# A change to a kernel

A Trainium2 kernel in raw Bass. Each change is traced through the code before it is run; then its result is given, and at the end why.

## The inputs

From the reference program:

~~~python
D_MODEL = 1024
BATCH = 1
SEQ = 1024
DEPTH = 1
DEC_BATCH = 8
DEC_SEQ = 8
PAST_LEN = 2048
PAGE_SIZE = 128
N_HEADS = 8
HEAD_DIM = 64
N_KV_HEADS = 2
GROUP = N_HEADS // N_KV_HEADS
ATTN_WIDTH = N_HEADS * HEAD_DIM
KV_WIDTH = N_KV_HEADS * HEAD_DIM
WINDOW = 128
BLOCK = WINDOW
POOL_WIDTH = D_MODEL // 2
POOL_WINDOWS = (2, 4, 8, 16)
N_POOL_GROUPS = len(POOL_WINDOWS)
POOL_GROUP_WIDTH = POOL_WIDTH // N_POOL_GROUPS
POOL_STATE = max(POOL_WINDOWS) - 1
D_FF = 4 * D_MODEL
N_BUCKETS = 32
MAX_DISTANCE = 128
RMS_EPS = 1e-6
NEG_INF = -1e30
IN_WIDTH = ATTN_WIDTH + 2 * KV_WIDTH + POOL_WIDTH + 2 * D_MODEL
SPLITS = (ATTN_WIDTH, ATTN_WIDTH + KV_WIDTH, ATTN_WIDTH + 2 * KV_WIDTH,
          ATTN_WIDTH + 2 * KV_WIDTH + POOL_WIDTH,
          ATTN_WIDTH + 2 * KV_WIDTH + POOL_WIDTH + D_MODEL)
kernel_name = "hybrid_swa_sink_pool_gated_decode_step"
_drawn_inputs = setup_inputs
def setup_inputs(seed: int = 0) -> dict:
    key = jax.random.key(seed)
    ks = jax.random.split(key, 24)
    nrm = lambda k, shape, s: jax.random.normal(k, shape, jnp.float32) * s
    n_pages = PAST_LEN // PAGE_SIZE
    del n_pages
    return {
        "x_prompt": nrm(ks[0], (BATCH, SEQ, D_MODEL), 1.0),
        "x_sample": nrm(ks[1], (DEC_BATCH, DEC_SEQ, D_MODEL), 1.0),
        "cache_k_win": nrm(ks[2], (DEPTH, DEC_BATCH, WINDOW, N_KV_HEADS, HEAD_DIM), 1.0),
        "cache_v_win": nrm(ks[3], (DEPTH, DEC_BATCH, WINDOW, N_KV_HEADS, HEAD_DIM), 1.0),
        "state_pool": nrm(ks[4], (DEPTH, DEC_BATCH, POOL_STATE, POOL_WIDTH), 1.0),
        "norm_pre_mix": 1.0 + nrm(ks[5], (DEPTH, D_MODEL), 0.05),
        "norm_post_mix": 1.0 + nrm(ks[6], (DEPTH, D_MODEL), 0.05),
        "norm_pre_mlp": 1.0 + nrm(ks[7], (DEPTH, D_MODEL), 0.05),
        "norm_post_mlp": 1.0 + nrm(ks[8], (DEPTH, D_MODEL), 0.05),
        "w_in": nrm(ks[9], (DEPTH, D_MODEL, IN_WIDTH), D_MODEL ** -0.5),
        "b_in": nrm(ks[10], (DEPTH, IN_WIDTH), 0.02),
        "attn_sinks": nrm(ks[11], (DEPTH, N_HEADS), 0.5),
        "rel_bias_table": nrm(ks[12], (N_BUCKETS, N_HEADS), 0.5),
        "w_attn_up": nrm(ks[13], (DEPTH, ATTN_WIDTH, D_MODEL), ATTN_WIDTH ** -0.5),
        "w_pool_grp": nrm(ks[14], (DEPTH, N_POOL_GROUPS, POOL_GROUP_WIDTH, POOL_GROUP_WIDTH), POOL_GROUP_WIDTH ** -0.5),
        "pool_scale": 1.0 + nrm(ks[15], (DEPTH, POOL_WIDTH), 0.1),
        "w_pool_up": nrm(ks[16], (DEPTH, POOL_WIDTH, D_MODEL), POOL_WIDTH ** -0.5),
        "w_out": nrm(ks[17], (DEPTH, D_MODEL, D_MODEL), D_MODEL ** -0.5),
        "w_mlp_up": nrm(ks[18], (DEPTH, D_MODEL, D_FF), D_MODEL ** -0.5),
        "w_mlp_down": nrm(ks[19], (DEPTH, D_FF, D_MODEL), D_FF ** -0.5),
    }
def setup_inputs(seed=0):
    import zlib
    import numpy as np
    out = dict(_drawn_inputs(seed))
    spreads = {}
    factors = {'b_in': 2.69, 'attn_sinks': 8.0}
    for name, (base, spread) in spreads.items():
        noise = np.random.default_rng([zlib.crc32(name.encode()), seed]).standard_normal(out[name].shape)
        drawn = base * np.exp(spread * noise) if base else spread * noise
        out[name] = __import__('jax').numpy.asarray(drawn.astype(out[name].dtype))
    for name, factor in factors.items():
        out[name] = (out[name] * factor).astype(out[name].dtype)
    return out
~~~

## The kernel

This version passes the check below. Parts that the changes do not touch are left out, as marked.

~~~python
import math
from contextlib import ExitStack
import numpy as np
import concourse.bass as bass
from concourse import mybir
D = 1024
SEQ = 1024
NB_DEC, T_DEC = 8, 8
SROWS = NB_DEC * T_DEC
ROWS = SEQ + SROWS
P = 128
KD = D // P
HEADS, HD, KVH = 8, 64, 2
# ... lines 14 to 16 left out
WIN = 128
PW = D // 2
PT_ = PW // P
PSTATE = 15
DFF = 4 * D
BUCKETS, MAXD = 32, 128
# ... lines 23 to 28 left out
NC_ = len(CH)
NBLK = SEQ // P
RT = NBLK + 1
KXW = WIN + T_DEC
FB = 4
NFB = DFF // (FB * P)
FY = 3 * P
SCALE = HD ** -0.5
U_K, U_V, U_Q, U_UP = 0, 1, 2, 6
U_D = 10
# ... lines 39 to 45 left out
G_M = G_E + 3 * KD
UP_G, DOWN_G = 3 * FB, 3 * KD
N_GROUPS = G_M + (UP_G + DOWN_G) * NFB
# ... lines 49 to 76 left out
FREED = []
# ... lines 78 to 101 left out
YCH = [(0, 512), (512, 384), (896, ROWS - 896)]
A_UNITS = 4 * GRP + 1
A_STEPS = A_UNITS + 3
FILL = NC_ * (U_D - U_Q - 1)
assert FILL == A_STEPS + 1
def filler(i):
    return U_Q + 1 + i // NC_, i % NC_
def build(nc, I, O):
# ... lines 110 to 112 left out
    with ctx:
# ... lines 114 to 120 left out
        CON = A3 + 8704
# ... lines 122 to 138 left out
        bias = at("bias", [P, HEADS, 2 * WIN], A1)
# ... lines 140 to 162 left out
        zz = at("zz", [P, 2, PT_, ROWS], R32, f32r)
        sga = at("sga", [P, ROWS], A3)
        sgp = at("sgp", [P, ROWS], A3 + T)
        mix = at("mix", [P, KD, ROWS], R16)
        hh = at("hh", [P, KD, ROWS], R16)
        wo = at("wo", [P, KD, 2, D], R24, f32r)
        xre = at("xre", [P, KD, ROWS], XN)
# ... lines 170 to 175 left out
        acc = at("acc", [P, KD, ROWS], R24)
        ff = at("ff", [P, 2, FB, ROWS], R32, f32r)
        xw = at("xw", [P, 2, 2, D], XN, f32r)
        yrow = at("yrow", [P, RT, D], XN + 16384)
        sqy = [at(f"sqy{i}", [P, 512], XN + 53248 + 2048 * i) for i in range(2)]
        ssy = at("ssy", [P, 512], XN + 57344)
        rsy = at("rsy", [P, 512], XN + 59392)
        ident = at("ident", [P, P], CON)
        ones = at("ones", [P, P], CON + 512)
        vec = at("vec", [P, 64], CON + 1024)
        sink = at("sink", [P, HEADS], CON + 1280)
        V_G1, V_G2, V_G3, V_PS, V_EPS = 34, 42, 50, 58, 62
        eps = vec[:, V_EPS:V_EPS + 1]
        raw = at("raw", [P, 2, D], RING)
        wr = at("wr", [P, 2, 2, D], RING + 8192, f32r)
        ps = ctx.enter_context(nc.psum_tensor("ps", [P, 8, 512], f32))
        bias_dram = nc.dram_tensor("bias_by_distance", [HEADS, FY], f32).ap()
        def sem(name):
            return ctx.enter_context(nc.semaphore(name))
        raw_in = [sem(f"raw_in{i}") for i in range(2)]
        w_hi, w_lo, done = sem("w_hi"), sem("w_lo"), sem("group_done")
        freed = {"A": sem("freed_by_scalar"), "D": sem("freed_by_vector")}
        x_in = [sem(f"x_in{i}") for i in range(RT)]
        gbc_in, vec_in, tab_in, kc_in, st_in = (sem(n) for n in ("gbc_in", "vec_in", "tab_in", "kc_in", "st_in"))
        late_in, src_in, rev_in, brow_out = (sem(n) for n in ("late_in", "src_in", "rev_in", "brow_out"))
        eps_set, ident_set, zeroed, consts = (sem(n) for n in ("eps_set", "ident_set", "zeroed", "consts"))
        x_ss, x_sd, x_rs, x_n, x_t, x_hi, x_lo = (sem("x_" + n) for n in ("ss", "sd", "rs", "n", "t", "hi", "lo"))
        vec_t, vec_r, brow_p, brow_r = (sem(n) for n in ("vec_t", "vec_r", "brow_p", "brow_r"))
        kc_t, kc_r, st_t, st_r = (sem(n) for n in ("kc_t", "kc_r", "st_t", "st_r"))
        sb_p, sb_r, bias_p, bias_r, pads = (sem(n) for n in ("sb_p", "sb_r", "bias_p", "bias_r", "pads"))
        v_t, v_r, vn_r, ko_r, kf_r, in_hi = (sem(n) for n in ("v_t", "v_r", "vn_r", "ko_r", "kf_r", "in_hi"))
        qk, s_free, stats, dvs, expd = (sem(n) for n in ("qk", "s_free", "stats", "dvs", "expd"))
        pt_t, pt_a, pt_d, pv = (sem(n) for n in ("pt_t", "pt_a", "pt_d", "pv"))
        o_norm, o_t, o_hi, o_lo = (sem(n) for n in ("o_norm", "o_t", "o_hi", "o_lo"))
        pl, pooled, st_o, st_or, z_hi = (sem(n) for n in ("pool_steps", "pooled", "st_o", "st_or", "z_hi"))
        mixed, m_hi, m_lo, e_sq, e_add = (sem(n) for n in ("mixed", "m_hi", "m_lo", "e_sq", "e_add"))
        n_sum, n_sd, n_rs, n_t, n_h, n_sq, n_add = (sem("n_" + n) for n in ("sum", "sd", "rs", "t", "h", "sq", "add"))
        n2_t, n2_hi, n2_lo, xr_in, xr_t = (sem(n) for n in ("n2_t", "n2_hi", "n2_lo", "xr_in", "xr_t"))
# ... lines 214 to 219 stand in the diff
            return g % 2 if g < G_GATE0 else g % 4
        def before_in_bank(g):
            q = g - 1
            while q >= 0 and bank_of(q) != bank_of(g):
                q -= 1
            return q
# ... lines 226 to 259 left out
        def ycs(c):
            return slice(YCH[c][0], YCH[c][0] + YCH[c][1])
        def cs(c):
            return slice(CH[c][0], CH[c][0] + CH[c][1])
        MAIN = [(j, c) for j in range(FB) for c in range(NC_)]
        EARLY = [o[1:] for o in BLOCK0[2 * FB:2 * FB + 3]]
        DOWN = [(m, c) for m in range(KD) for c in range(NC_)]
        def place(m):
            return (m + KD - 2) % KD
# ... lines 269 to 279 stand in the diff
            return bank_of(g_up(blk if isinstance(blk, int) else 1, j, c))
        def bank_down(blk, m, c):
            return bank_of(g_down(blk if isinstance(blk, int) else 1, m, c))
        def vcol(n):
            return {U_K: GRP, U_V: GRP + 1}.get(n, n - U_Q if n < U_UP else n)
        MX, MM, NM, DD, ES, LL, RR = range(7)
# ... lines 286 to 291 left out
        def o_place(u, part, half):
            if u < A_UNITS - 1:
                c0 = (2 * (u % 4) + half) * P
                return qo[:, part, u // 4, c0:c0 + P], ps[:, 7, half * P:(half + 1) * P]
            c0 = SEQ + half * 4 * T_DEC
            dst = qo[:, part, :, c0:c0 + 4 * T_DEC].rearrange("p i (b t) -> p i b t", t=T_DEC)
            src = ps[:, 7, half * P:(half + 1) * P].rearrange("p (b i t) -> p i b t", b=4, i=GRP)
            return dst, src
        @block.sync
        def _(sp):
            def unit(n, s):
                sp.dma_start(raw[:, s, :], I["weights"][n]).then_inc(raw_in[s], 16)
            def x_load(r):
                if r < NBLK:
                    sp.dma_start(xrow[:, r, :], I["x_prompt"][0, r * P:(r + 1) * P, :]).then_inc(x_in[r], 16)
                else:
                    sp.dma_start(xrow_s[:, :], I["x_sample"].rearrange("b t n -> (b t) n")).then_inc(x_in[r], 16)
            x_load(0)
            sp.dma_start(gbc[:, :], I["norm_pre_mix"].to_broadcast([P, D])).then_inc(gbc_in, 16)
            sp.dma_start(vecrow[:, :], I["vectors"]).then_inc(vec_in, 16)
            x_load(1)
            sp.dma_start(table[:, :], I["rel_bias_table"]).then_inc(tab_in, 16)
            sp.dma_start(onehot[:, :], I["bucket_onehot"]).then_inc(tab_in, 16)
# ... lines 315 to 317 left out
            sp.dma_start(kcache[:, :, :], I["cache_k_win"][0].rearrange("b s g d -> s b (g d)")).then_inc(kc_in, 16)
            x_load(4)
            unit(U_V, 1)
            sp.dma_start(state_in[:, :], I["state_pool"][0].rearrange("b s n -> (b s) n")).then_inc(st_in, 16)
            for r in range(5, RT):
                x_load(r)
            with sp.Fori(1, N_UNITS // 2) as pair:
                for s in range(2):
# ... lines 326 to 333 stand in the diff
                    sp.dma_start(O["y_sample"].rearrange("b t n -> (b t) n"), yrow[0:SROWS, r, :]).then_inc(y_out, 16)
            sp.wait_ge(y_out, 16 * RT)
        @block.gpsimd
        def _(pool):
            pool.memset(eps, EPS).then_inc(eps_set, 1)
            pool.memset(ident[:, :], 0.0).then_inc(zeroed, 1)
# ... lines 340 to 344 left out
            pool.memset(ones[:, :], 1.0).then_inc(consts, 1)
# ... lines 346 to 373 left out
            pool.memset(upp[:, :, 0:PSTATE], 0.0).then_inc(pads, 1)
# ... lines 375 to 397 left out
            pool.wait_ge(pads, 1)
            EXT = PSTATE + T_DEC
            row = [lambda a, n, q=pool_s[i]: q[:, a:a + n] for i in range(2)]
            per_seq = [lambda a, n, q=pool_s[i]: q[:, 0:NB_DEC * EXT].rearrange("p (b s) -> p b s", s=EXT)[:, :, a:a + n]
                       for i in range(2)]
            for t in range(PT_):
                w = 2 ** (t + 1)
                for c, (c0, width) in enumerate(CH):
                    width = min(width, SEQ - c0)
                    pool.wait_ge(freed["A"], FREED[g_in(U_UP + t, c)][1])
# ... lines 408 to 463 left out
        def _(act):
            def split(n):
# ... lines 466 to 468 left out
                act.activation(slot(n)[0], raw[:, n % 2, :], ACT.Copy).then_inc(w_hi, 1)
            def x_stats(r):
# ... lines 471 to 476 left out
                act.activation(rs[0:n, r:r + 1], ss[0:n, r:r + 1], ACT.Sqrt, bias=eps[0:n], scale=1.0 / D).then_inc(x_sd, 1)
            def x_high(r):
# ... lines 479 to 481 left out
                act.activation(xn[:, 0, :, r * P:r * P + n], src[:, :, 0:n], ACT.Copy).then_inc(x_hi, 1)
            def in_group(n, c):
                g = g_in(n, c)
                c0, w = CH[c]
                b = vec[:, vcol(n):vcol(n) + 1]
                act.wait_ge(done, g + 1)
                src = ps[:, bank_of(g), 0:w]
                if n == U_V:
                    act.activation(vT[:, cs(c)], src, ACT.Identity, bias=b).then_inc(freed["A"], 1)
                elif n >= U_UP:
                    t = n - U_UP
                    np_ = min(w, SEQ - c0)
                    one = act.activation(upp[:, t, PSTATE + c0:PSTATE + c0 + np_], src[:, 0:np_], ACT.Identity, bias=b)
                    if w > np_:
                        one = act.activation(ups[:, t, :, PSTATE:],
                                             src[:, np_:w].rearrange("p (b s) -> p b s", s=T_DEC), ACT.Identity, bias=b)
                    one.then_inc(freed["A"], 1)
                else:
                    dst = kk[:, 0, cs(c)] if n == U_K else qo[:, 0, n - U_Q, cs(c)]
                    act.activation(dst, src, ACT.Identity, bias=b).then_inc(in_hi, 1)
            act.wait_ge(eps_set, 1)
            act.activation(rs[:, 0:1], eps, ACT.Sqrt).then_inc(x_sd, 1)
# ... lines 504 to 516 left out
            act.activation(kxT[:, :, 0:WIN], ps[:, 6:8, :].rearrange("p a (b n) -> p (a b) n", n=P), ACT.Copy)\
# ... lines 518 to 522 left out
            in_group(U_K, 0)
            x_high(5)
            x_stats(7)
            in_group(U_V, 0)
# ... lines 527 to 529 left out
            in_group(U_K, 1)
            x_high(8)
            in_group(U_V, 1)
            in_group(U_K, 2)
            split(U_Q)
            in_group(U_V, 2)
            in_group(U_Q, 0)
            split(U_Q + 1)
            act.wait_ge(v_t, 1)
            act.activation(vnew[:, :, :], ps[0:T_DEC, 6:8, :].rearrange("p a (b n) -> p (a b) n", n=P), ACT.Copy)\
                .then_inc(vn_r, 1)
            act.activation(kout[:, 0, :], ps[:, 4, 0:P], ACT.Copy).then_inc(ko_r, 1)
            act.activation(kout[0:SROWS, 1, :], ps[0:SROWS, 4, P:2 * P], ACT.Copy).then_inc(ko_r, 1)
            in_group(U_Q, 1)
            act.wait_ge(bias_p, 1)
            act.activation(bias[:, :, :], ps[:, 4:8, :].rearrange("p a (b n) -> p (a b) n", n=2 * WIN), ACT.Copy)\
                .then_inc(bias_r, 1)
            in_group(U_Q, 2)
            in_group(*filler(0))
            split(U_Q + 2)
            for s in range(A_STEPS):
                u = s - 3
                if 0 <= u < A_UNITS:
                    act.wait_ge(o_t, u + 1)
                    for half in range(2):
                        dst, src = o_place(u, 0, half)
                        act.activation(dst, src, ACT.Copy).then_inc(o_hi, 1)
                u = s
                if u < A_UNITS:
                    act.wait_ge(stats, u + 1)
                    act.activation(stat[:, ES, u % 4, :], stat[:, DD, u % 4, :], ACT.Exp, scale=SCALE)
                    for x in range(4):
                        k0, kw = keys(u, x)
                        p_ = pr[:, u % 2, x, k0:k0 + kw]
# ... lines 564 to 580 stand in the diff
                g = g_gate(j, x, c)
                act.wait_ge(done, g + 1)
                if j:
                    act.wait_ge(mixed, 3 * (j - 1) + c + 1)
                act.activation((sga, sgp)[x][:, cs(c)], ps[:, bank_of(g), 0:CH[c][1]], ACT.Sigmoid,
                               bias=vec[:, 10 + KD * x + j:11 + KD * x + j]).then_inc(freed["A"], 1)
# ... lines 587 to 593 left out
            act.activation(stout[0:PSTATE, 0, :], ps[0:PSTATE, 6, :], ACT.Copy).then_inc(st_or, 1)
            act.activation(stout[0:SROWS, 1, :], ps[0:SROWS, 7, :], ACT.Copy).then_inc(st_or, 1)
            for t in range(PT_):
                for c in range(NC_):
                    g = G_GRP + NC_ * t + c
                    act.wait_ge(done, g + 1)
                    act.activation(zz[:, 0, t, cs(c)], ps[:, bank_of(g), 0:CH[c][1]], ACT.Copy,
                                   scale=vec[:, V_PS + t:V_PS + t + 1]).then_inc(z_hi, 1)
# ... lines 602 to 609 left out
            for c in range(NC_):
                act.wait_ge(mixed, 3 * (KD - 1))
                act.activation(xn[:, 0, 0:KD - 1, cs(c)], mix[:, 0:KD - 1, cs(c)], ACT.Copy).then_inc(m_hi, 1)
# ... lines 613 to 617 left out
                act.activation(xn[:, 0, KD - 1, cs(c)], mix[:, KD - 1, cs(c)], ACT.Copy).then_inc(m_hi, 1)
            def product_square(c, m, src):
                total, square, w = (ssa, sqa, CH[c][1]) if c < NC_ else (ssy, sqy, YCH[c - NC_][1])
                if m == 0 and c:
                    act.wait_ge(n_sum, 2 * c - 1 if c <= NC_ else NC_ + c)
                if m >= 3:
                    act.wait_ge(e_add, 7 * c + m - 2)
                dst = total if m == 0 else square[m % 2]
                act.activation(dst[:, 0:w], src, ACT.Square).then_inc(e_sq, 1)
            def root(s, w, dst=rstd):
                act.wait_ge(n_sum, s + 1)
                act.activation(dst[:, 0:w], ps[:, 4, 0:w], ACT.Sqrt, bias=eps, scale=1.0 / D).then_inc(n_sd, 1)
            def norm_part(c, m):
# ... lines 631 to 633 left out
                elif m <= 4:
                    for k in (2 * m - 2, 2 * m - 1):
# ... lines 636 to 642 left out
                        act.activation((ssb if k == 0 else sqb[k % 2])[:, 0:w], hh[:, k, cs(c)], ACT.Square).then_inc(n_sq, 1)
                elif m == 5:
                    root(2 * c + 1, w)
                else:
                    for k in range(4 * (m - 6), 4 * (m - 5)):
                        act.wait_ge(n2_t, KD * c + k + 1)
                        act.activation(xn[:, 0, k, cs(c)], sqb[k % 2][:, 0:w], ACT.Copy).then_inc(n2_hi, 1)
            def hidden(blk, j, c):
# ... lines 651 to 653 left out
                if isinstance(blk, int) and e < 2:
                    act.wait_ge(e_add, 7 * NC_)
                else:
                    act.wait_ge(f_lo, e - 1)
                act.activation(f, ps[:, bank_up(blk, j, c), 0:w], ACT.Relu).then_inc(freed["A"], 1)
                act.wait_ge(freed["A"], per_block(lambda b: FREED[g_up(b, j, c)][1], blk))
                act.activation(f, f, ACT.Square).then_inc(f_sq, 1)
                act.wait_ge(f_sq, e + 1)
                act.activation(ff[:, 0, j, cs(c)], f, ACT.Copy).then_inc(f_hi, 1)
            def split_mlp(blk, x):
# ... lines 664 to 666 left out
                act.activation(wr[:, n % 2, 0, :], raw[:, n % 2, :], ACT.Copy).then_inc(w_hi, 1)
# ... lines 668 to 676 left out
            for st in range(NC_ + 1):
                for m in range(KD):
                    if st < NC_:
                        g = G_E + KD * st + m
                        act.wait_ge(done, g + 1)
                        product_square(st, m, ps[:, bank_of(g), 0:CH[st][1]])
                        act.activation(hh[:, m, cs(st)], ps[:, bank_of(g), 0:CH[st][1]], ACT.Copy).then_inc(freed["A"], 1)
# ... lines 684 to 709 left out
                    act.wait_ge(done, per_block(lambda b: G_M + 36 * b + UP_G + 6 * (x - 5) + 1, blk))
                    split_mlp(blk, x) if x < 8 else split_mlp(blk + 1, 0)
            with act.Fori(1, LAST) as blk:
                mlp_block(blk)
            for j, c in MAIN:
                hidden(LAST, j, c)
# ... lines 716 to 741 stand in the diff
                        y_part(st - 1, m)
        @block.vector
        def _(dve):
            def lo(n):
                dve.wait_ge(w_hi, n + 1)
                hi_, lo_ = slot(n)
# ... lines 748 to 753 left out
            def x_scale(r):
# ... lines 755 to 759 left out
                dve.scalar_tensor_tensor(out=x, in0=x, scalar=rs[0:n, r:r + 1], in1=gbc[0:n, :],
                                         op0=ALU.mult, op1=ALU.mult).then_inc(x_n, 1)
            def x_low(r):
                n = P if r < NBLK else SROWS
                dve.wait_ge(x_hi, r + 1)
                src = ps[:, 2 + 2 * (r % 2):4 + 2 * (r % 2), :].rearrange("p a (k n) -> p (a k) n", n=P)
                dve.tensor_tensor(xn[:, 1, :, r * P:r * P + n], src[:, :, 0:n],
                                  xn[:, 0, :, r * P:r * P + n].bitcast(f32), ALU.subtract).then_inc(x_lo, 1)
            his = [0]
            def in_group(n, c):
                g = g_in(n, c)
                w = CH[c][1]
                b = vec[:, vcol(n):vcol(n) + 1]
                if n == U_V or n >= U_UP:
                    return
                his[0] += 1
                dve.wait_ge(in_hi, his[0])
                src = ps[:, bank_of(g), 0:w]
                dst = kk if n == U_K else qo[:, :, n - U_Q, :]
                if c == NC_ - 1:
                    new = src[:, w - SROWS:w]
                    if n == U_K:
                        dve.tensor_scalar(kf[:, :], src[:, w - SROWS - WIN:w], b, None, ALU.add).then_inc(kf_r, 1)
                        dve.wait_ge(kc_r, 1)
                        dve.tensor_scalar(kxT[:, :, WIN:], new.rearrange("p (b s) -> p b s", s=T_DEC), b, None, ALU.add)
                    else:
                        dve.tensor_scalar(qs[:, :, n - U_Q, :], new.rearrange("p (b s) -> p b s", s=T_DEC), b, None, ALU.add)
                dve.scalar_tensor_tensor(out=dst[:, 1, cs(c)], in0=src, scalar=b, in1=dst[:, 0, cs(c)].bitcast(f32),
                                         op0=ALU.add, op1=ALU.subtract).then_inc(freed["D"], 1)
# ... lines 789 to 791 left out
            x_low(0)
            dve.wait_ge(vec_t, 1)
            dve.tensor_copy(vec[:, 0:62], ps[:, 6, 0:62]).then_inc(vec_r, 1)
            x_scale(2)
            lo(U_K)
            dve.wait_ge(brow_p, 1)
# ... lines 798 to 805 stand in the diff
            x_low(3)
            x_scale(6)
            x_low(4)
            in_group(U_K, 0)
            dve.wait_ge(st_t, 1)
            dve.tensor_copy(ups[:, :, :, 0:PSTATE],
                            ps[:, 6, 0:PT_ * NB_DEC * PSTATE].rearrange("p (t b s) -> p t b s", t=PT_, b=NB_DEC))\
                .then_inc(st_r, 1)
            x_low(5)
            x_scale(7)
            x_low(6)
            x_scale(8)
            x_low(7)
            in_group(U_K, 1)
            x_low(8)
            in_group(U_K, 2)
            lo(U_Q)
            in_group(U_Q, 0)
# ... lines 824 to 826 left out
            in_group(U_Q, 1)
            dve.wait_ge(sb_p, 1)
            chained(dve.tensor_copy(bias_s[:, :, :], ps[:, 3, 0:KVH * (KXW + 1)].rearrange("p (g n) -> p g n", g=KVH)))
            dve.tensor_scalar(bias_s[:, :, KXW:], bias_s[:, :, KXW:], 1.0 / SCALE, None, ALU.mult)
            chained(dve.tensor_scalar(sink[:, :], sink[:, :], 1.0 / SCALE, None, ALU.mult))
            in_group(U_Q, 2)
            in_group(*filler(0))
            lo(U_Q + 2)
            for s in range(A_STEPS):
                u = s
                if u < A_UNITS:
# ... lines 838 to 842 left out
                    for x in range(4):
                        k0, kw = keys(u, x)
                        bi = bias_s[:, x // 2, 0:KXW] if u == A_UNITS - 1 else bias[:, GRP * (x // 2) + u // 4, k0:k0 + kw]
                        one = dve.tensor_tensor_reduce(out=pr[:, u % 2, x, k0:k0 + kw], in0=scores(x)[:, k0:k0 + kw],
                                                       in1=bi, scale=1.0, scalar=-3e38, op0=ALU.add, op1=ALU.max,
                                                       accum_out=stat[:, MX, u % 4, x:x + 1])
                    one.then_inc(s_free, 1)
# ... lines 850 to 854 left out
                    v4 = lambda row: stat[:, row, u % 4, :].rearrange("p (g b) -> p g b", g=KVH)
                    chained(dve.tensor_tensor(v4(MM), v4(MX), sk, ALU.max))
                    dve.tensor_tensor(v4(DD), sk, v4(MM), ALU.subtract)
                    dve.tensor_scalar(stat[:, NM, u % 4, :], stat[:, MM, u % 4, :], -SCALE, None, ALU.mult).then_inc(stats, 1)
                u = s - 2
                if 0 <= u < A_UNITS:
                    dve.wait_ge(expd, u + 1)
                    chained(dve.tensor_tensor(stat[:, RR, u % 4, :], stat[:, LL, u % 4, :], stat[:, ES, u % 4, :], ALU.add))
# ... lines 863 to 866 left out
                    dve.tensor_tensor(orow[:, :, :, :].rearrange("p b g d -> p g b d"),
                                      ps[:, 6, 0:4 * HD].rearrange("p (g b d) -> p g b d", g=KVH, d=HD),
                                      stat[:, RR, u % 4, :].rearrange("p (g b) -> p g b", g=KVH).unsqueeze(3)
                                      .to_broadcast([P, KVH, 2, HD]), ALU.mult).then_inc(o_norm, 1)
                u = s - 3
                if 0 <= u < A_UNITS:
                    dve.wait_ge(o_hi, 2 * u + 2)
# ... lines 874 to 888 stand in the diff
            lo(U_D + 2)
            for t in range(PT_):
                for c in range(NC_):
                    g = G_GRP + NC_ * t + c
                    dve.wait_ge(z_hi, NC_ * t + c + 1)
                    dve.scalar_tensor_tensor(out=zz[:, 1, t, cs(c)], in0=ps[:, bank_of(g), 0:CH[c][1]],
                                             scalar=vec[:, V_PS + t:V_PS + t + 1], in1=zz[:, 0, t, cs(c)].bitcast(f32),
                                             op0=ALU.mult, op1=ALU.subtract).then_inc(freed["D"], 1)
            def mix_part(j, c, x):
# ... lines 898 to 900 left out
                dve.wait_ge(freed["A"], FREED[g_gate(j, x, c)][1])
                dve.tensor_tensor(gate, ps[:, bank_of(g), 0:w], gate, ALU.mult).then_inc(freed["D"], 1)
                if x:
                    dve.wait_ge(freed["D"], FREED[g][1])
                    dve.tensor_tensor(mix[:, j, cs(c)], sga[:, cs(c)], gate, ALU.add).then_inc(mixed, 1)
# ... lines 906 to 924 left out
            def invert(s, w, r=rstd):
                dve.wait_ge(n_sd, s + 1)
                dve.reciprocal(r[:, 0:w], r[:, 0:w]).then_inc(n_rs, 1)
                dve.wait_ge(n_rs, s + 1)
            def norm_part(c, m):
                w = CH[c][1]
                if m == 0:
                    invert(2 * c, w)
                elif m <= 4:
                    for k in (2 * m - 2, 2 * m - 1):
                        h = hh[:, k, cs(c)]
                        dve.scalar_tensor_tensor(out=h, in0=h, scalar=vec[:, V_G1 + k:V_G1 + k + 1], in1=rstd[:, 0:w],
                                                 op0=ALU.mult, op1=ALU.mult).then_inc(n_t, 1)
                    for k in (2 * m - 2, 2 * m - 1):
                        h = hh[:, k, cs(c)]
                        dve.wait_ge(n_t, KD * c + k + 1)
                        dve.wait_ge(xr_t, KD * c + k + 1)
                        dve.tensor_tensor(h, h, ps[:, 5 + k % 2, 0:w], ALU.add).then_inc(n_h, 1)
                elif m == 5:
                    invert(2 * c + 1, w)
                else:
                    for k0 in (4 * (m - 6), 4 * (m - 6) + 2):
                        for k in (k0, k0 + 1):
                            if k >= 2:
                                dve.wait_ge(n2_lo, KD * c + k - 1)
                            dve.scalar_tensor_tensor(out=sqb[k % 2][:, 0:w], in0=hh[:, k, cs(c)],
                                                     scalar=vec[:, V_G2 + k:V_G2 + k + 1], in1=rstd[:, 0:w],
                                                     op0=ALU.mult, op1=ALU.mult).then_inc(n2_t, 1)
# ... lines 953 to 966 left out
            def gather(blk, m, c):
                g, w = g_down(blk, m, c), (YCH if is_block(blk, LAST) else CH)[c][1]
                dve.wait_ge(done, g + 1)
                src = ps[:, bank_down(blk, m, c), 0:w]
                a = acc[:, place(m), ycs(c) if is_block(blk, LAST) else cs(c)]
                if is_block(blk, 0):
                    dve.tensor_copy(a, src).then_inc(freed["D"], 1)
                else:
                    dve.tensor_tensor(a, a, src, ALU.add).then_inc(freed["D"], 1)
            for st in range(NC_ + 1):
                for m in range(KD):
                    if st and m == 0:
                        dve.wait_ge(freed["A"], FREED[G_E + KD * st - 1][1])
# ... lines 980 to 1014 left out
            with dve.Fori(1, LAST) as blk:
                mlp_block(blk)
            for j, c in MAIN:
                hidden_low(LAST, j, c)
                if c == 0:
# ... lines 1020 to 1026 stand in the diff
                    for k in (2 * i + 1, 2 * i):
                        a = acc[:, place(k), ycs(c)]
                        one = dve.scalar_tensor_tensor(out=a, in0=a, scalar=vec[:, V_G3 + k:V_G3 + k + 1],
                                                       in1=rsy[:, 0:YCH[c][1]], op0=ALU.mult, op1=ALU.mult)
                        one.then_inc(y_t, 1)
# ... lines 1032 to 1043 stand in the diff
                        gather(LAST, m, st)
                    if st == 0 and m in (0, 1):
                        lo(U_LASTD + 2 + m)
                    if st:
                        y_part(st - 1, m)
        @block.tensor
        def _(pe):
            def need(n):
                pe.wait_ge(w_lo, n + 1)
            def bank_free(g):
                q = before_in_bank(g)
                if q >= 0:
                    pe.wait_ge(freed[FREED[q][0]], FREED[q][1])
            def products(out, terms, inc):
                last = len(terms) - 1
                for i, ((wh, wl), (rh, rl)) in enumerate(terms):
                    pe.matmul(out, wh, rh, start=(i == 0), stop=False)
                    pe.matmul(out, wh, rl, start=False, stop=False)
                    mm = pe.matmul(out, wl, rh, start=False, stop=(i == last))
                if inc:
                    mm.then_inc(done, 1)
# ... lines 1065 to 1072 left out
            def turn(out, src, n=P):
                return pe.transpose(out, src, ident[0:n, 0:n])
            def x_turn(r):
# ... lines 1076 to 1079 left out
                for k in range(KD):
                    src = xrow[:, r, k * P:(k + 1) * P] if r < NBLK else xrow_s[:, k * P:(k + 1) * P]
                    mm = turn(ps[:, 2 + 2 * (r % 2) + k // 4, (k % 4) * P:(k % 4) * P + n], src, n)
                mm.then_inc(x_t, 1)
# ... lines 1084 to 1086 left out
            turn(ps[:, 6, 0:62], vecrow[:, :], 62).then_inc(vec_t, 1)
# ... lines 1088 to 1094 left out
            for b in range(NB_DEC):
                mm = turn(ps[:, 6 + b // 4, (b % 4) * P:(b % 4 + 1) * P], kcache[:, b, :])
            mm.then_inc(kc_t, 1)
            def kv_group(n, c):
                need(n)
                pe.wait_ge(x_lo, min(3 * c + 3, RT))
# ... lines 1101 to 1106 left out
            for t in range(PT_):
                ns = NB_DEC * PSTATE
                mm = turn(ps[:, 6, t * ns:(t + 1) * ns], state_in[:, t * P:(t + 1) * P], ns)
            mm.then_inc(st_t, 1)
# ... lines 1111 to 1121 left out
            pe.wait_ge(freed["A"], FREED[g_in(U_V, 2)][1])
            pe.wait_ge(st_r, 1)
            pe.wait_ge(x_lo, RT)
# ... lines 1125 to 1130 left out
            turn(ps[0:SROWS, 4, P:2 * P], kf[:, WIN:]).then_inc(v_t, 1)
# ... lines 1132 to 1137 left out
            for i in range(4):
                mm = pe.matmul(ps[:, 4 + i, :], anti[:, :], bias_rev[:, 2 * i:2 * i + 2, :], start=True, stop=True)
# ... lines 1140 to 1143 left out
            def score_products(u):
# ... lines 1145 to 1148 left out
                if u < A_UNITS - 1:
                    if u % 4 == 0:
                        pe.wait_ge(freed["D"], FREED[g_in(U_Q + u // 4, 2)][1])
                    for x in (0, 2, 1, 3):
# ... lines 1153 to 1160 left out
                        mm = pe.matmul(out, q_[1], k_[0], start=False, stop=True)
                else:
                    for b in range(NB_DEC):
                        for g in range(KVH):
                            lane, part = slice(g * HD, (g + 1) * HD), slice(32 * (b % 4), 32 * (b % 4) + 32)
                            mm = pe.matmul(scores(2 * g + b // 4)[part, 0:KXW], qs[lane, b, :, :].rearrange("p i t -> p (i t)"),
                                           kxT[lane, b, :], start=True, stop=True)
                mm.then_inc(qk, 1)
            def turn_probs(u):
# ... lines 1170 to 1175 left out
                for x in range(4):
                    k0, kw = keys(u, x)
                    for h in range(2):
# ... lines 1179 to 1181 left out
                        mm = turn(ps[0:n, 4 + x // 2, ((2 * x + h) % 4) * P:((2 * x + h) % 4 + 1) * P],
                                  pr[:, u % 2, x, a:a + n])
                mm.then_inc(pt_t, 1)
            def weigh_values(u):
# ... lines 1186 to 1189 left out
                if u < A_UNITS - 1:
                    for x in range(4):
                        g, b = x // 2, 2 * (u % 4) + x % 2
                        for h in range(2):
                            if b + h:
                                mm = pe.matmul(ps[:, 6, x * HD:(x + 1) * HD], pt[:, 2 * x + h, :],
                                               vr[:, b - 1 + h, g * HD:(g + 1) * HD],
                                               start=(h == 0 or b == 0), stop=(h == 1))
                else:
                    pe.wait_ge(late_in, 16 * 3)
                    for b in range(NB_DEC):
                        for g in range(KVH):
# ... lines 1202 to 1204 left out
                            mm = pe.matmul(out, pt[0:T_DEC, 2 * x + 1, part], vnew[:, b, g * HD:(g + 1) * HD],
                                           start=False, stop=True)
                mm.then_inc(pv, 1)
            def turn_outputs(u):
# ... lines 1209 to 1211 left out
                for half in range(2):
                    mm = turn(ps[:, 7, half * P:(half + 1) * P], orow[:, half, :, :].rearrange("p g d -> p (g d)"))
# ... lines 1214 to 1241 left out
            for t in range(PT_):
                mm = turn(ps[0:SROWS, 7, t * P:(t + 1) * P], tails[:, t, PSTATE:])
            mm.then_inc(st_o, 1)
            for t in range(PT_):
                for c in range(NC_):
# ... lines 1247 to 1250 left out
                    mm = pe.matmul(ps[:, bank_of(g), 0:np_], wgrp[:, t, :], upp[:, t, c0:c0 + np_],
                                   start=True, stop=True)
                    if w > np_:
                        mm = pe.matmul(ps[:, bank_of(g), np_:w], wgrp[:, t, :], ups[:, t, :, PSTATE:], start=True, stop=True)
# ... lines 1255 to 1267 left out
            def feature_sum(s, src, w):
                if s:
                    pe.wait_ge(n_sd, s)
                pe.matmul(ps[:, 4, 0:w], ones[:, :], src[:, 0:w], start=True, stop=True).then_inc(n_sum, 1)
            def x_again(c, m):
                c0, w = CH[c]
                if 1 <= m <= 4:
                    for k in (2 * m - 2, 2 * m - 1):
                        if k == 0:
                            pe.wait_ge(xr_in, 16 * min(3 * c + 3, RT))
                        if KD * c + k >= 2:
                            pe.wait_ge(n_h, KD * c + k - 1)
                        for r in range((w + P - 1) // P):
                            n = min(P, w - r * P)
                            src = xre[:, k, c0 + r * P:c0 + r * P + P] if n == P else xre_s[:, k, :]
                            mm = turn(ps[:, 5 + k % 2, r * P:r * P + n], src, n)
                        mm.then_inc(xr_t, 1)
            def norm_sums(c, m):
                if m == 0:
                    pe.wait_ge(e_add, 7 * (c + 1))
# ... lines 1288 to 1291 left out
            def up_group(blk, j, c, n):
# ... lines 1293 to 1296 left out
                else:
                    q1 = before_in_bank(g_up(1, j, c))
                    assert FREED[q1][0] == FREED[before_in_bank(g_up(2, j, c))][0]
                    pe.wait_ge(freed[FREED[q1][0]], per_block(lambda b: FREED[before_in_bank(g_up(b, j, c))][1], blk))
# ... lines 1301 to 1303 left out
            def down_group(blk, m, c, n):
                g = g_down(blk, m, c)
                col, w = (ycs(c), YCH[c][1]) if is_block(blk, LAST) else (cs(c), CH[c][1])
# ... lines 1307 to 1309 left out
                else:
                    q1 = before_in_bank(g_down(1, m, c))
                    pe.wait_ge(freed[FREED[q1][0]], per_block(lambda b: FREED[before_in_bank(g_down(b, m, c))][1], blk))
# ... lines 1313 to 1357 left out
                        pe.wait_ge(f_lo, e_up(blk, FB - 1, c) + 1)
                    down_group(blk, m, c, U_M + FB + m // 2)
            with pe.Fori(1, LAST) as blk:
                mlp_block(blk)
            for j, c in MAIN:
                n = U_M + 8 * LAST + j
# ... lines 1364 to 1395 stand in the diff
                        n = U_LASTD + m // 2
                        if st == 0 and m % 2 == 0:
                            need(n)
# ... lines 1399 to 1404 stand in the diff
    half = BUCKETS // 2
    out = np.zeros((BUCKETS, WIN), np.float32)
    for n in range(WIN):
        d = WIN - 1 - n
        b = d if d < half else min(BUCKETS - 1, half + int(math.log(d / half) / math.log(MAXD / half) * (BUCKETS - half)))
# ... lines 1410 to 1450 left out
def kernel(**inputs):
# ... lines 1452 to 1459 left out
    given.update(weights=weight_units(x), vectors=vector_rows(x), sink_rows=_np.ascontiguousarray(sink_rows(x)),
# ... lines 1461 to 1469 left out
~~~

## The check

Each version is built for the chip and then run in the instruction-level simulator with its race detector on. The run must end, and the outputs must be finite and agree with the reference within bounds. A version can fail by a data race, a semaphore race, a deadlock, NaN or inf, wrong values, a read of memory that it has not written, or a refusal by the build. The simulator fills memory that was never written with NaN and refuses most reads of bytes that still belong to an earlier tile. The race detector takes semaphore waits and drains, with what follows from them, as order. Queue order serves between TensorE's matmuls and transposes, except in the row-tile case below; on another engine it does not order a compute instruction's write after an earlier compute instruction's read, whatever the distance. It also counts as data races, when nothing orders them, two engines on one PSUM bank and 32-partition quadrant, reads included; two matmuls from different row tiles of one tiling mode into one bank and quadrant; and two Pool instructions in which different Q7 cores both read or both write the same 16 partitions, the cores being counted from each operand's start partition. A wait on an engine's compute instruction covers its earlier compute instructions. Most reads of SBUF or PSUM bytes last written under another tensor's name are refused, padding included.

## Change 1, to the kernel above

~~~diff
--- before.py
+++ after.py
@@ -214,6 +214,7 @@
         f_sq, f_hi, f_lo = sem("f_sq"), sem("f_hi"), sem("f_lo")
         y_t, y_h, y_hp, y_p = (sem(n) for n in ("y_t", "y_h_vector", "y_h_pool", "y_p"))
         y_r = [sem(f"y_read{half}") for half in range(2)]
+        hr_p, hr_r, y_g, y_e, y_last = (sem(n) for n in ("h_rows_turned", "h_rows_read", "y_gained", "y_end_turned", "y_last"))
         y_out, moved_out, rows_out, state_out = (sem(n) for n in ("y_out", "moved_out", "rows_out", "state_out"))
         block = ctx.enter_context(nc.Block())
         def bank_of(g):
@@ -269,11 +270,10 @@
         DOWN0 = [o[1:] for o in BLOCK0[UP_G + 3:]]
         U_LASTD = U_M + 8 * LAST + FB
         STAGE3 = [(j, c) for c in range(2) for j in range(FB)]
-        Y_AT = {(2, 2): [0], (2, 4): [1], (2, 6): [2], (2, 7): [3], (3, 1): [4], (3, 2): [5], (3, 3): [6], (3, 7): [7, 8]}
+        Y_AT = {(2, 2): [0], (2, 4): [1], (2, 6): [2], (2, 7): [3], (3, 0): [4], (3, 1): [5], (3, 2): [6]}
+        Y_END = (RT - 2, RT - 1)
         Y_PAIR = {(1, 2): (0, 0), (1, 4): (0, 1), (1, 6): (0, 2), (2, 0): (0, 3)}
-        Y_PAIR.update({(c + 1, 2 + i): (c, i) for c in (1, 2) for i in range(KD // 2)})
-        def y_turned(r, half):
-            return 2 * r + half + 1 if r < RT - 2 else 2 * (RT - 2) + 2 * half + (r - RT + 2) + 1
+        Y_PAIR.update({(2, 2 + i): (1, i) for i in range(KD // 2)})
         def y_chunk(r):
             return max(c for c in range(NC_) if YCH[c][0] <= r * P)
         def bank_up(blk, j, c):
@@ -326,8 +326,11 @@
                     sp.wait_ge(w_lo, pair * 2 + (s - 1))
                     unit(pair * 2 + s, s)
             for r in range(RT):
-                for half in range(2):
-                    sp.wait_ge(y_r[half], r + 1)
+                if r in Y_END:
+                    sp.wait_ge(y_last, r - Y_END[0] + 1)
+                else:
+                    for half in range(2):
+                        sp.wait_ge(y_r[half], r + 1)
                 if r < NBLK:
                     sp.dma_start(O["y_prompt"][0, r * P:(r + 1) * P, :], yrow[:, r, :]).then_inc(y_out, 16)
                 else:
@@ -564,17 +567,17 @@
                         one = act.activation(p_, p_, ACT.Exp, bias=stat[:, NM, u % 4, x:x + 1], scale=SCALE,
                                              accum_out=stat[:, LL, u % 4, x:x + 1])
                     one.then_inc(expd, 1)
-                if s + 1 < FILL:
-                    n, c = filler(s + 1)
-                    if n == U_UP and c == 0:
-                        act.wait_ge(pads, 1)
-                    in_group(n, c)
                 u = s - 1
                 if 0 <= u < A_UNITS:
                     act.wait_ge(pt_t, u + 1)
                     if u:
                         act.wait_ge(pv, u)
                     act.activation(pt[:, 0:4, :], ps[:, 4, :].rearrange("p (b n) -> p b n", n=P), ACT.Copy).then_inc(pt_a, 1)
+                if s + 1 < FILL:
+                    n, c = filler(s + 1)
+                    if n == U_UP and c == 0:
+                        act.wait_ge(pads, 1)
+                    in_group(n, c)
                 if s + 1 < FILL and c == 0:
                     split(n + 1)
             def gate(j, x, c):
@@ -716,26 +719,38 @@
                 if c == 0:
                     split(U_M + 8 * LAST + j + 1)
             def y_part(c, m):
-                if m == 1:
+                if m == 1 and c < NC_ - 1:
                     if c:
                         act.wait_ge(y_t, KD * c)
                     root(2 * NC_ + c, YCH[c][1], rsy)
-                tiles = Y_AT.get((c + 1, m), [])
-                for half in range(2):
-                    for r in tiles:
-                        if half and r >= RT - 2:
-                            continue
+                for r in Y_AT.get((c + 1, m), []):
+                    for half in range(2):
+                        act.wait_ge(y_p, 2 * r + half + 1)
+                        act.activation(yrow[:, r, half * 512:(half + 1) * 512], ps[:, 4 + 2 * (r % 2) + half, :],
+                                       ACT.Copy).then_inc(y_r[half], 1)
+                if (c, m) == (NC_ - 1, 2):
+                    act.wait_ge(y_t, KD * c)
+                    act.wait_ge(n_sum, 3 * NC_)
+                    for q, r in enumerate(Y_END):
                         n = min(P, ROWS - r * P)
-                        act.wait_ge(y_p, y_turned(r, half))
-                        act.activation(yrow[0:n, r, half * 512:(half + 1) * 512], ps[0:n, 4 + 2 * (r % 2) + half, :],
-                                       ACT.Copy).then_inc(y_r[half], 1)
+                        one = act.activation(rsy[0:n, q:q + 1], ps[0:n, 6, q:q + 1], ACT.Sqrt, bias=eps[0:n], scale=1.0 / D)
+                    one.then_inc(n_sd, 1)
             split(U_LASTD + 1)
             for st in range(NC_ + 1):
                 for m in range(KD):
+                    if (st, m) == (1, 0):
+                        for q, r in enumerate(Y_END):
+                            n = min(P, ROWS - r * P)
+                            act.wait_ge(hr_p, q + 1)
+                            act.activation(yrow[0:n, r, :], ps[0:n, 4 + 2 * q:6 + 2 * q, :].rearrange("p a n -> p (a n)"),
+                                       ACT.Copy).then_inc(hr_r, 1)
                     if st < NC_:
                         g = g_down(LAST, m, st)
                         act.wait_ge(freed["D"], FREED[g][1])
-                        product_square(NC_ + st, m, acc[:, place(m), ycs(st)])
+                        a = acc[:, place(m), ycs(st)]
+                        product_square(NC_ + st, m, a)
+                        if st == NC_ - 1:
+                            act.activation(a, a, ACT.Copy, scale=vec[:, V_G3 + m:V_G3 + m + 1]).then_inc(y_g, 1)
                     if st == 0 and m in (0, 1):
                         split(U_LASTD + 2 + m)
                     if st:
@@ -798,8 +813,8 @@
             dve.wait_ge(consts, 1)
             dve.tensor_scalar(brow[:, WIN:2 * WIN], ps[0:HEADS, 7, 0:P], 1.0 / SCALE, None, ALU.mult).then_inc(brow_r, 1)
             x_low(1)
+            x_low(2)
             x_scale(3)
-            x_low(2)
             lo(U_V)
             x_scale(4)
             x_scale(5)
@@ -874,15 +889,15 @@
                     for half in range(2):
                         dst, src = o_place(u, 1, half)
                         dve.tensor_tensor(dst, src, o_place(u, 0, half)[0].bitcast(f32), ALU.subtract).then_inc(o_lo, 1)
-                if s + 1 < FILL:
-                    n, c = filler(s + 1)
-                    in_group(n, c)
                 u = s - 1
                 if 0 <= u < A_UNITS:
                     dve.wait_ge(pt_t, u + 1)
                     if u:
                         dve.wait_ge(pv, u)
                     dve.tensor_copy(pt[:, 4:8, :], ps[:, 5, :].rearrange("p (b n) -> p b n", n=P)).then_inc(pt_d, 1)
+                if s + 1 < FILL:
+                    n, c = filler(s + 1)
+                    in_group(n, c)
                 if s + 1 < FILL and c == 0:
                     lo(n + 1)
             lo(U_D + 1)
@@ -1020,7 +1035,7 @@
                     lo(U_M + 8 * LAST + j + 1)
             lo(U_LASTD + 1)
             def y_part(c, m):
-                if m == 1:
+                if m == 1 and c < NC_ - 1:
                     invert(2 * NC_ + c, YCH[c][1], rsy)
                 if (c + 1, m) in Y_PAIR:
                     c, i = Y_PAIR[c + 1, m]
@@ -1032,12 +1047,16 @@
                     dve.wait_ge(y_t, KD * c + k + 2)
                     h = hh[:, k, ycs(c)]
                     dve.tensor_tensor(h, h, acc[:, place(k), ycs(c)], ALU.add).then_inc(y_h, 1)
-                if (c, m) == (NC_ - 1, 7):
-                    for r in (RT - 2, RT - 1):
+                if (c, m) == (NC_ - 1, 2):
+                    invert(3 * NC_ - 1, len(Y_END), rsy)
+                    for q, r in enumerate(Y_END):
                         n = min(P, ROWS - r * P)
-                        dve.wait_ge(y_p, y_turned(r, 1))
-                        dve.wait_ge(y_r[1], r)
-                        dve.tensor_copy(yrow[0:n, r, D // 2:D], ps[0:n, 5 + 2 * (r % 2), :]).then_inc(y_r[1], 1)
+                        dve.wait_ge(hr_r, q + 1)
+                        dve.wait_ge(y_e, q + 1)
+                        row = yrow[0:n, r, :]
+                        dve.scalar_tensor_tensor(out=row, in0=ps[0:n, 2 * q:2 * q + 2, :].rearrange("p a n -> p (a n)"),
+                                                 scalar=rsy[0:n, q:q + 1], in1=row, op0=ALU.mult, op1=ALU.add)\
+                            .then_inc(y_last, 1)
             for st in range(NC_ + 1):
                 for m in range(KD):
                     if st < NC_:
@@ -1364,32 +1383,54 @@
                 if c == 0:
                     need(n)
                 up_group(LAST, j, c, n)
+            def residual_rows():
+                pe.wait_ge(n_sd, 2 * NC_)
+                for q, r in enumerate(Y_END):
+                    n = min(P, ROWS - r * P)
+                    for k in range(KD):
+                        mm = turn(ps[0:n, 4 + 2 * q + k // 4, (k % 4) * P:(k % 4 + 1) * P], hh[:, k, r * P:r * P + n])
+                    mm.then_inc(hr_p, 1)
             def y_part(c, m):
-                if m == 1:
+                if m == 1 and c < NC_ - 1:
                     pe.wait_ge(e_add, 7 * (NC_ + c + 1))
-                    if c == 2:
-                        pe.wait_ge(y_r[0], 3)
+                    if c == 0:
+                        pe.wait_ge(hr_r, 1)
                     feature_sum(2 * NC_ + c, ssy, YCH[c][1])
-                tiles = Y_AT.get((c + 1, m), [])
-                for half in range(2):
-                    if half == 0 and tiles:
+                for r in Y_AT.get((c + 1, m), []):
+                    if c < NC_ - 1:
                         pe.wait_ge(n_sd, 2 * NC_ + c + 1)
-                        if tiles[0] >= 2:
-                            pe.wait_ge(y_r[0], tiles[-1] - 1)
-                            pe.wait_ge(y_r[1], tiles[-1] - 1)
-                    for k in range(4 * half, 4 * half + 4):
-                        for r in tiles:
-                            if r == tiles[0]:
-                                q = KD // 2 * y_chunk(r) + k // 2 + 1
-                                if k % 2:
-                                    pe.wait_ge(y_hp, q)
-                                else:
-                                    pe.wait_ge(y_h, q)
+                    if r >= 2:
+                        pe.wait_ge(y_r[0], r - 1)
+                        pe.wait_ge(y_r[1], r - 1)
+                    else:
+                        pe.wait_ge(hr_r, 2)
+                    for k in range(KD):
+                        q = KD // 2 * y_chunk(r) + k // 2 + 1
+                        if k % 2:
+                            pe.wait_ge(y_hp, q)
+                        else:
+                            pe.wait_ge(y_h, q)
+                        mm = turn(ps[:, 4 + 2 * (r % 2) + k // 4, (k % 4) * P:(k % 4 + 1) * P],
+                                  hh[:, k, r * P:(r + 1) * P])
+                        if k % 4 == 3:
+                            mm.then_inc(y_p, 1)
+                if (c, m) == (NC_ - 1, 2):
+                    q0, q1 = FREED[N_GROUPS - 1]
+                    pe.wait_ge(freed[q0], q1)
+                    for k in range(KD):
+                        pe.wait_ge(y_g, k + 1)
+                        for q, r in enumerate(Y_END):
                             n = min(P, ROWS - r * P)
-                            mm = turn(ps[0:n, 4 + 2 * (r % 2) + half, (k % 4) * P:(k % 4 + 1) * P],
-                                      hh[:, k, r * P:r * P + n])
-                            if k % 4 == 3:
-                                mm.then_inc(y_p, 1)
+                            mm = turn(ps[0:n, 2 * q + k // 4, (k % 4) * P:(k % 4 + 1) * P],
+                                      acc[:, place(k), r * P:r * P + n])
+                            if k == KD - 1:
+                                mm.then_inc(y_e, 1)
+                    pe.wait_ge(e_add, 7 * 2 * NC_)
+                    pe.wait_ge(y_r[0], 6)
+                    for q, r in enumerate(Y_END):
+                        n, a = min(P, ROWS - r * P), r * P - YCH[c][0]
+                        mm = pe.matmul(ps[0:n, 6, q:q + 1], ssy[:, a:a + n], ones[:, 0:1], start=True, stop=True)
+                    mm.then_inc(n_sum, 1)
             for st in range(NC_ + 1):
                 for m in range(KD):
                     if st < NC_:
@@ -1399,6 +1440,8 @@
                         if m == 0:
                             pe.wait_ge(f_lo, e_up(LAST, FB - 1, min(st + 1, 2)) + 1)
                         down_group(LAST, m, st, n)
+                        if (st, m) == (1, 0):
+                            residual_rows()
                     if st:
                         y_part(st - 1, m)
 def bucket_onehot():
~~~

### Trace

1. Inventory, in diff order.
 - Five semaphores are added: `hr_p, hr_r, y_g, y_e, y_last`.
 - `Y_AT` moves tiles 4, 5, 6 to (3,0), (3,1), (3,2). `Y_END` = (7, 8). `Y_PAIR` loses chunk 2. `y_turned` goes.
 - SP waits on `y_last` for tiles 7 and 8.
 - ACT attention loop: the `pt` copy now precedes the filler `in_group`.
 - ACT tail: `yrow` tiles 7 and 8 are filled from banks 4..7, `acc` chunk 2 is scaled in place, and a two-column Sqrt goes into `rsy`.
 - DVE: `x_low(2)` before `x_scale(3)`; the same filler swap; final `scalar_tensor_tensor` from banks 0..3 into `yrow`.
 - PE: `residual_rows` into banks 4..7, `acc` transposes into banks 0..3, and two one-column matmuls into bank 6.

2. `x_low(2)` first: does it wait on `x_scale(3)`? It waits `x_hi` 3, which follows the turn of tile 2, and that needs `x_scale(2)`, issued earlier on DVE. Turn 2 reuses banks 2 and 3, read by `x_low(0)`, also earlier. The hidden bodies of `x_turn` and `x_high` cannot be checked further. Nothing printed forms a cycle.

3. Filler swap. At step s, ACT and DVE now wait `pt_t` >= s before evacuating filler s+1. PE's loop order is left out. `in_hi` and `his` keep their order, because fillers are not reordered among themselves. Filler banks alternate between 0 and 1, so for its bank a filler on PE is held only by the group two before it. A cycle would need PE to issue filler s+3 before `turn_probs(s-1)`, which no printed line suggests. Left open at low weight.

4. `residual_rows`, at (st,m) = (1,0). PE waits `n_sd` 6, so the Sqrt that read bank 4 for s=5 is complete. Banks 5 and 6 were last read by the DVE `n_h` adds, which precede the squares behind sum 5. Tile 7 fills banks 4 and 5, `hr_p`=1; tile 8 fills 6 and 7 on partitions 0..63, `hr_p`=2. `hh` columns 896..1087 still hold the residual, since chunk 2 has left `Y_PAIR`. ACT copies each and raises `hr_r` to 1 and 2. The copy writes `yrow` at XN+45056..XN+53248, below `sqy` at XN+53248. The old `xn` readers there are the up products, earlier on PE than `hr_p`, so the wait covers them.

5. Can (1,0)/(1,1) deadlock? ACT copies both residual tiles before `product_square(4, 0)`, which waits `n_sum` 7. PE reaches sum 6 in `y_part(0,1)`, after `e_add` 28 and `hr_r` 1. Both come from work ACT has already issued. Closed by the `hr_r` block standing first in ACT's m loop.

6. Transposes of tiles 0..6. Tiles 0 and 1, at (2,2) and (2,4), wait `n_sd` 8 (bank 4 read by root 7) and `hr_r` 2. Tile 2 waits both `y_r` >= 1, tile 6 waits both >= 5, matching the two-tile bank rotation. For tile 6, `y_chunk` is 1, so k=7 needs `y_hp` 8. DVE supplies `y_h` 8 at (2,5). Pool's loop for `y_hp` is left out. If it follows `Y_PAIR` it adapts; if it still ran chunk 2 it would wait for `y_t` beyond 16. That cannot be settled from the printed code.

7. The final part, at (3,2). PE waits for the last down group's release, so banks 0..3 have been read by the gathers. `y_g` k+1 guards each `acc[:, place(k), ...]` read. `y_e` reaches 1 for tile 7 and 2 for tile 8 at k=7. Then `e_add` 42 guards `ssy`, and `y_r[0]` >= 6 guards bank 6, last used by tile 5 (banks 6 and 7). Offsets are a=0, n=128 and a=128, n=64, within the 192 columns of chunk 2. The second `start=True` clears bits but not data, as the PSUM page of the Trainium skill states, so column 0 survives. `n_sum` becomes 9 and ACT waits for 9.

8. `rsy`: ACT waits `y_t` 16, so the DVE readers for chunk 1 are finished. ACT writes columns 0 and 1 (column 1 on 64 partitions). The reciprocal reads 128 partitions of both; the upper half of column 1 holds the finite value of chunk 1, so no unwritten bytes are read. `n_sd`=9 matches `invert(8, ...)`. The last DVE instruction has one tensor input in PSUM and one in SBUF, which is legal. `hr_r`, `y_e` and the wait inside `invert` order its reads.

9. Arithmetic: the residual row plus transposed (acc × gain), times 1/rms per row, equals the former result. `place(k)` is used on both sides, and the gain is `V_G3 + m` for `place(m)`. Values agree if the order holds.

10. The in-place scale on ACT, st = 2. For m = 0 the instructions are:
 `act.activation(dst[:, 0:w], src, ACT.Square).then_inc(e_sq, 1)` with `src` = `a` = `acc[:, place(0), 896:1088]`, then directly
 `act.activation(a, a, ACT.Copy, scale=...).then_inc(y_g, 1)`.
 Is the write of `a` ordered after the Square's read of `a`? `product_square` is printed whole: its waits (`n_sum` 8 at m=0, `e_add` 35+m-2 at m>=3) stand before the Square, and none follows it. The Copy has no wait on `e_sq`. `freed["D"]` was waited before the Square and says only that the gather wrote `a`. The check states that on an engine other than TensorE, queue order does not order a write after an earlier read, whatever the distance. The pair is therefore unordered, for all eight m.

11. Could a later or indirect wait cover it? At m=3 the wait on `e_add` reaches back to squares of smaller m, never to the Square of the same m. Pool's add consumes `e_sq` but does not hold the Copy. Elsewhere the kernel puts its own wait between dependent ACT instructions, for example `act.wait_ge(f_sq, e + 1)` in `hidden`; nothing similar stands here. The suspicion stays open and becomes the finding.

12. Before the change, DVE scaled `acc` chunk 2 in place under `y_t`, after the `n_sd` chain that follows every Square and its adds. Moving the scale to ACT beside the Square dropped that order.

13. Weighing. The certain fault on every schedule is the unordered ACT read and write of the same `acc` bytes at (2,0) through (2,7). Pool's unseen chunk loop and PE's unseen attention order are weaker risks of a hang. Counts, banks and arithmetic otherwise agree. The forecast is a data race reported on `acc` between two ScalarE instructions.

Verdict before the run: it fails with a data race (chance of passing: 17 in 100).

### Result

The version passed the check.

## Why change 1 passed

A near version deadlocked:

~~~text
DeadlockException: Deadlock detected!
simulate(): machine quiescent with 13 timeline(s) still parked — deadlock:
  Core 0: ACT waits for PE, PE waits for ACT.
  The program has branches, so an instruction said to be still to come may never run.
  Core 0: ACT is stuck at I-1976 (Activation, kernel.py:629): n_sum (Sem178) is 6 and must be >= 7. PE I-9572 (Matmult, kernel.py:1290) would add 1, but comes 1 instruction after I-9571, where PE is stuck; 2 more instructions would add to it.
[cut]
~~~

From that version to this one:

~~~diff
--- before.py
+++ after.py
@@ -739,4 +739,10 @@
             for st in range(NC_ + 1):
                 for m in range(KD):
+                    if (st, m) == (1, 0):
+                        for q, r in enumerate(Y_END):
+                            n = min(P, ROWS - r * P)
+                            act.wait_ge(hr_p, q + 1)
+                            act.activation(yrow[0:n, r, :], ps[0:n, 4 + 2 * q:6 + 2 * q, :].rearrange("p a n -> p (a n)"),
+                                       ACT.Copy).then_inc(hr_r, 1)
                     if st < NC_:
                         g = g_down(LAST, m, st)
@@ -746,10 +752,4 @@
                         if st == NC_ - 1:
                             act.activation(a, a, ACT.Copy, scale=vec[:, V_G3 + m:V_G3 + m + 1]).then_inc(y_g, 1)
-                        if (st, m) == (1, 0):
-                            for q, r in enumerate(Y_END):
-                                n = min(P, ROWS - r * P)
-                                act.wait_ge(hr_p, q + 1)
-                                act.activation(yrow[0:n, r, :], ps[0:n, 4 + 2 * q:6 + 2 * q, :].rearrange("p a n -> p (a n)"),
-                                               ACT.Copy).then_inc(hr_r, 1)
                     if st == 0 and m in (0, 1):
                         split(U_LASTD + 2 + m)
~~~

The easiest break is the cycle around the residual rows. PE turns tiles 7 and 8 into banks 4 to 7 in `residual_rows()`. Then, in `y_part(0, 1)`, it waits `pe.wait_ge(hr_r, 1)` before `feature_sum(6, ...)` raises `n_sum` to 7. ACT's `product_square(4, 0, ...)` waits for exactly that 7. Here the copies that raise `hr_r` stand first, under `if (st, m) == (1, 0):`, before `product_square`, so PE's wait is met.

The near version had them after `product_square`. Its message shows ACT stuck with `n_sum` at 6, needing 7, and PE parked at I-9571, one instruction before I-9572, which would add it. That I-9571 is the `hr_r` wait is likely: the message does not name its semaphore. The two further increments fit sum 7 and the final row sum.

The other risk is the ACT `Square` reading `a`, then the `Copy` scaling `a` in place with no wait. The run reported no race. Likely the checker does not report it because the `Copy` itself reads the same bytes before it writes them, so the later read stands for the earlier one. No message confirms this. The Trainium skill calls ScalarE's queue strict FIFO and gives a same-engine read-after-write hazard, but does not state this write-after-read case.

Counts close elsewhere: `e_add` 42 covers `ssy`, `y_r[0]` 6 frees bank 6, `y_g` guards `acc`.

On a chip. No chip run of this version is shown, and a pass in the simulator leaves that open.

The trace in hindsight. Steps 10, 11 and 13 went wrong. They took `act.activation(a, a, ACT.Copy, scale=...)` after the `Square` of `a` as a race that would be reported, in step 13's words the "certain fault on every schedule". The facts were right: no wait stands between the two. What was assumed is that the check's sentence on a write after an earlier read also covers a writer that reads exactly those bytes itself. The printed operands show that this is a narrower case: input and output are the same `a`, the same range the `Square` read. That called for lower confidence, though the printed rule has no exemption and its wording favoured the trace. Step 12 is sound as history but proves no fault.

Step 5 closed the real deadlock risk with the right line, the `hr_r` block first in ACT's m loop. It then got no weight in step 13, which named only unseen orders as hang risks. The recounted numbers in steps 4 to 8 hold.

To carry over. When a new handshake crosses an existing one in a shared loop, check that the instruction that releases the other engine stands before any wait on what that engine issues next. Treat a same-engine in-place update after a read of the same bytes as an uncertain race, not a certain one.
